# A change to a kernel

A Trainium2 kernel in Tile. Each change is traced through the code before it is run; then its result is given, and at the end why.

## The inputs

From the reference program:

~~~python
D_MODEL = 1024
BATCH = 1
SEQ = 1024
DEPTH = 1
EPS = 1e-6
GMLP_WIDTH = 768
GMLP_GROUPS = 4
GMLP_GROUP_DIM = GMLP_WIDTH // GMLP_GROUPS
GMLP_CHUNK = 128
HEAD_DIM = 64
HEADS_PER_GROUP = 4
DILATED_GROUPS = ((128, 1), (512, 4), (2048, 16))
N_ATTN_GROUPS = 3
N_ATTN_HEADS = N_ATTN_GROUPS * HEADS_PER_GROUP
ATTN_WIDTH = N_ATTN_HEADS * HEAD_DIM
ATTN_OUT_WIDTH = HEADS_PER_GROUP * HEAD_DIM
ATTN_BLOCK = 128
ROPE_THETA = 500000.0
ROT_DIM = HEAD_DIM // 4
N_BRANCHES = 2
IN_WIDTH = 2 * GMLP_WIDTH + 3 * ATTN_WIDTH + N_BRANCHES * D_MODEL
D_FF = 2816
CONV_WIDTH = 3
kernel_name = "hybrid_gmlp_dilated_attn_convffn"
_drawn_inputs = setup_inputs
def setup_inputs(seed: int = 0) -> dict:
    key = jax.random.key(seed)
    ks = jax.random.split(key, 16)
    f32 = jnp.float32
    nrm = lambda k, shape, scale: jax.random.normal(k, shape, f32) * scale
    return {
        "x": nrm(ks[0], (BATCH, SEQ, D_MODEL), 1.0),
        "positions": jnp.broadcast_to(jnp.arange(SEQ, dtype=jnp.int32), (BATCH, SEQ)),
        "mix_norm_g": 1.0 + nrm(ks[1], (DEPTH, D_MODEL), 0.02),
        "w_in": nrm(ks[2], (DEPTH, D_MODEL, IN_WIDTH), D_MODEL ** -0.5),
        "gmlp_norm_g": 1.0 + nrm(ks[3], (DEPTH, GMLP_WIDTH), 0.02),
        "w_spatial": nrm(ks[4], (DEPTH, GMLP_GROUPS, GMLP_CHUNK, GMLP_CHUNK), GMLP_CHUNK ** -0.5),
        "b_spatial": 1.0 + nrm(ks[5], (DEPTH, GMLP_GROUPS, GMLP_CHUNK), 0.1),
        "w_branch_a": nrm(ks[6], (DEPTH, GMLP_WIDTH, D_MODEL), GMLP_WIDTH ** -0.5),
        "w_branch_b": nrm(ks[7], (DEPTH, ATTN_OUT_WIDTH, D_MODEL), ATTN_OUT_WIDTH ** -0.5),
        "w_out": nrm(ks[8], (DEPTH, D_MODEL, D_MODEL), D_MODEL ** -0.5),
        "ffn_norm_g": 1.0 + nrm(ks[9], (DEPTH, D_MODEL), 0.02),
        "w_up": nrm(ks[10], (DEPTH, D_MODEL, 2 * D_FF), D_MODEL ** -0.5),
        "conv_w": nrm(ks[11], (DEPTH, CONV_WIDTH, D_FF), CONV_WIDTH ** -0.5),
        "conv_b": nrm(ks[12], (DEPTH, D_FF), 0.01),
        "w_down": nrm(ks[13], (DEPTH, D_FF, D_MODEL), D_FF ** -0.5),
        "final_norm_g": 1.0 + nrm(ks[14], (D_MODEL,), 0.02),
    }
def setup_inputs(seed=0):
    import zlib
    import numpy as np
    out = dict(_drawn_inputs(seed))
    spreads = {}
    factors = {'mix_norm_g': 4.562,
     'gmlp_norm_g': 8.0,
     'ffn_norm_g': 11.238,
     'conv_b': 31.624,
     'final_norm_g': 8.244}
    for name, (base, spread) in spreads.items():
        noise = np.random.default_rng([zlib.crc32(name.encode()), seed]).standard_normal(out[name].shape)
        drawn = base * np.exp(spread * noise) if base else spread * noise
        out[name] = __import__('jax').numpy.asarray(drawn.astype(out[name].dtype))
    for name, factor in factors.items():
        out[name] = (out[name] * factor).astype(out[name].dtype)
    return out
~~~

## The kernel

This version passes the check below. Parts that the changes do not touch are left out, as marked.

~~~python
from contextlib import ExitStack
from fractions import Fraction
import numpy as np
import concourse.bass as bass
import concourse.tile as tile
from concourse import mybir
from concourse._compat import with_exitstack
from concourse.masks import make_identity
F32 = mybir.dt.float32
F32R = mybir.dt.float32r
BF16 = mybir.dt.bfloat16
I32 = mybir.dt.int32
# ... lines 13 to 21 left out
HALF = 512
# ... lines 23 to 27 left out
NFF = DFF // P
# ... lines 29 to 37 left out
def inv_two_pi_parts(n):
# ... lines 39 to 43 left out
    for i in range(n):
        unit = Fraction(1, 2 ** (14 + 12 * i))
        c = (rest / unit).__floor__()
        parts.append(float(c * unit))
        rest -= c * unit
    return parts
def input_pairs():
# ... lines 51 to 55 left out
    for p in range(3):
        pairs.append(("zv", p))
# ... lines 58 to 65 left out
    for dt in (0, 1, 2, 3, "zu", 4, 5, 6, 7):
        if dt == "zu":
            for p in range(3):
                pairs.append(("zu", p))
                cols += run(OFF_U + 256 * p, 256)
        else:
            pairs.append(("ga", dt))
# ... lines 73 to 93 left out
):
# ... lines 95 to 118 left out
    QK = KT // 2
    NK = NFF // 2
# ... lines 121 to 134 left out
    def to_parts(hi, lo, src, lo_eng):
        nc.scalar.activation(hi, src, AF.Copy)
        fn = lambda: lo_eng.tensor_tensor(lo, src, f32(hi), ALU.subtract)
        if written[0] and lo_eng is nc.vector:
            waiting.append(fn)
        else:
            fn()
    def low(n):
        for _ in range(min(n, len(waiting))):
            waiting.pop(0)()
    def write_order():
        stack = ExitStack()
        stack.enter_context(
            tc.manual_schedule(engines={mybir.EngineType.DVE, mybir.EngineType.Activation})
        )
        written[0] = True
        return stack
    def end_order(stack):
        low(len(waiting))
        written[0] = False
        stack.close()
    def rms_scale(name, src, width, junk):
# ... lines 157 to 159 left out
        nc.gpsimd.tensor_scalar(me, ms, 1.0 / width, EPS, ALU.mult, ALU.add)
# ... lines 161 to 163 left out
    def load_broadcast(dst, src):
        nc.sync.dma_start(dst, src.partition_broadcast(P).rearrange("q o d -> q (o d)"))
    clock = [0]
    pending = {}
    def after(lag, fn):
        pending.setdefault(clock[0] + lag, []).append(fn)
    def tick():
        clock[0] += 1
        for fn in pending.pop(clock[0], []):
            fn()
    def drain():
        while pending:
# ... lines 176 to 179 left out
    def left_parts(rows_of, name, src, part):
        arena, row = rows_of[name]
        for kt in range(QK):
            t = left[name, kt] = two(arena, row + kt)
            c = part * HALF + kt * P
            hi, lo = (t[:, a].rearrange("p (b t) -> p b t", b=4) for a in range(2))
            to_parts(hi, lo, src[:, :, c : c + P], nc.vector)
    PAIRS, _ = input_pairs()
    NP_IN = len(PAIRS)
# ... lines 189 to 192 left out
    cxp = cx_stack.enter_context(tc.tile_pool(name="cxp", bufs=1))
# ... lines 194 to 198 left out
    C = [cpool.tile([P, 2, 1024], F32, name=f"C{i}") for i in range(2)]
    C.append(cxp.tile([P, 2, 1024], F32, name="C2"))
# ... lines 201 to 211 left out
    def weight_sums(st_a, st_v, t3s, key, name, t3_tile, sum_eng):
        if name == "P6":
            b11, b12, b22 = (flat(x) for x in (st_a[:, :QK], st_v[:, :QK], st_v[:, QK:]))
            t3s[key] = t3_tile()
            sum_eng.tensor_tensor(t3s[key], b22, b12, ALU.subtract)
            nc.vector.tensor_tensor(b12, b12, b11, ALU.subtract)
            nc.vector.tensor_tensor(b11, b22, b12, ALU.subtract)
        elif name == "P4":
            b21, t2 = flat(st_a[:, QK:]), flat(st_a[:, :QK])
            sum_eng.tensor_tensor(b21, b21, t2, ALU.subtract)
    def weight_src(st_a, st_v, t3s, key, name):
        if name == "P7":
            return t3s.pop(key).rearrange("p (k c) -> p k c", k=QK)
        st = st_a if name in ("P1", "P2", "P6", "P4") else st_v
        return st[:, QK:] if name in ("P2", "P4", "P3") else st[:, :QK]
# ... lines 227 to 233 stand in the diff
            raws[n, 0], raws.get((n, 1)), in_t3, n, name,
            lambda: wt.tile([P, HALF], F32, name=f"wt3_{n}", tag="t3", bufs=1), nc.vector,
        )
    def in_split(n, name):
        i = counts["in_op"]
        counts["in_op"] += 1
        op = G1[:, 4 + i % OPS_IN, :].rearrange("p (a k c) -> p a k c", a=2, k=QK)
        src = weight_src(raws[n, 0], raws.get((n, 1)), in_t3, n, name)
        in_ops[n, name] = op
        return (
            lambda: nc.scalar.activation(op[:, 0], src, AF.Copy),
            lambda: nc.vector.tensor_tensor(op[:, 1], src, f32(op[:, 0]), ALU.subtract),
        )
    def in_op(n, name):
        if (n, name) not in summed:
# ... lines 249 to 255 stand in the diff
    in_order += [(FIRST + 1, name) for name in ("P2", "P6", "P7", "P5", "P4", "P3")]
    for n in range(FIRST + 2, NP_IN):
        in_order += [(n, name) for name in ("P1", "P6", "P2", "P7", "P5", "P4", "P3")]
    in_ready = {"load": 0, "op": 0}
    def in_ahead(i, far, look):
        while in_ready["load"] < min(i + far, len(in_order)):
            n, name = in_order[in_ready["load"]]
            if name == "P1" or name == "P6":
                in_load(n, int(name == "P6"))
            in_ready["load"] += 1
        while in_ready["op"] < min(i + look, len(in_order)):
# ... lines 267 to 273 stand in the diff
    def x_half(kt, h):
        return X[:, kt, h * HALF : (h + 1) * HALF]
    def load_x(h, kts):
        for kt in kts:
            nc.sync.dma_start(x_half(kt, h), xt[kt, :, h * HALF : (h + 1) * HALF])
    rows_of = [
        [C[2][:, 0], C[2][:, 1], YC[:, 0], YC[:, 1]], [C[1 + b // 2][:, b % 2] for b in range(4)]
    ]
# ... lines 282 to 288 left out
    def load_lead(kt, cs=slice(0, HALF)):
# ... lines 290 to 294 left out
    for kt in range(1, KT):
# ... lines 296 to 308 left out
        for _ in range(n):
# ... lines 310 to 318 left out
    def root(h):
        me = small.tile([P, 4], F32, name=f"me_x{h}", tag="me4", bufs=2)
        rs = rss[h] = small.tile([P, 4], F32, name=f"rs_x{h}", tag="rs4", bufs=2)
        for cs in (slice(0, 3), slice(3, 4)):
            n = cs.stop - cs.start
            nc.gpsimd.tensor_scalar(me[:, cs], mss[h][:, cs], 1.0 / D, EPS, ALU.mult, ALU.add)
            nc.gpsimd.tensor_tensor(rs[:, cs], me[:, cs], mhalf.to_broadcast([P, n]), ALU.pow)
    dgs = [YC[:, i, upper] for i in range(2)]
    def diagonal(h):
        for b in range(4):
            dg, rs = dgs[h][:, b * P : (b + 1) * P], rss[h][:, b : b + 1]
            nc.vector.tensor_scalar(dg, ident, rs, (-1.0, 1.0)[h], ALU.mult, ALU.mult)
# ... lines 331 to 343 left out
    def in_left(name, k):
        arena, row = IN_ROWS[name]
        for kt in (2 * k, 2 * k + 1):
            left[name, kt] = two(arena, row + kt)
        rows = arena[:, row + 2 * k : row + 2 * k + 2, :]
        hi, lo = rows[:, :, lower], rows[:, :, upper]
        src = Z[:, 2 * k : 2 * k + 2] if name == "S1" else pair_of(k, *QUARTERS[name])
        if name in NEGATED:
            return (
                lambda: nc.scalar.activation(hi, src, AF.Copy, scale=-1.0),
                lambda: nc.vector.scalar_tensor_tensor(
                    lo, src, -1.0, f32(hi), ALU.mult, ALU.subtract
                ),
            )
        return (
            lambda: nc.scalar.activation(hi, src, AF.Copy),
            lambda: nc.vector.tensor_tensor(lo, src, f32(hi), ALU.subtract),
# ... lines 361 to 363 left out
    def both(*items):
        for item in items:
            for fn in item:
                fn()
    U_ROWS = {(0, 0): (R, 4), (0, 1): (R, 8), (1, 0): (G1, 0), (1, 1): (G0, 4)}
    raw_x = {}
    def raw_left(h, kt, n=2):
# ... lines 371 to 375 left out
        hi, lo = rows[:, :, lower], rows[:, :, upper]
        return (
            lambda: nc.scalar.activation(hi, xs, AF.Copy),
            lambda: nc.vector.tensor_tensor(lo, xs, f32(hi), ALU.subtract),
        )
    def scale_x(h, kt, bc):
        xs = x_half(kt, h)
        nc.vector.scalar_tensor_tensor(xs, xs, chan[:, kt : kt + 1], bc, ALU.mult, ALU.mult)
# ... lines 384 to 411 left out
    LEFT = {"P1": "A11", "P2": "A12", "P6": "S2", "P7": "S3", "P5": "S1", "P4": "A22", "P3": "S4"}
    SHARED = {"P2": "P1", "P4": "P7", "P3": "P5"}
    in_banks = {}
    held = []
    def in_product(n, name):
# ... lines 417 to 419 left out
        elif name == "P1" or n >= 3:
# ... lines 421 to 424 left out
        op = in_ops.pop((n, name))
        for i, (w, a, kt) in enumerate(HIGH_FIRST):
# ... lines 427 to 434 left out
        if (n, name) == (FIRST, "P4"):
            held.append(lambda: in_evict(n, name, acc))
        else:
            in_evict(n, name, acc)
            while held:
                held.pop()()
    def in_evict(n, name, acc):
        kind, _ = PAIRS[n]
        func = FUNC.get(kind, AF.Copy)
        src = in_turn(n, acc)
        c11, c12, c21, c22 = (c_half(n, i, h) for h in range(2) for i in range(2))
        add = nc.vector.tensor_tensor
# ... lines 447 to 450 left out
        if name == "P1":
            nc.scalar.activation(c12, src, AF.Copy)
        elif name == "P6":
            add(c12, c12, src, ALU.add)
        elif name == "P2":
            nc.scalar.activation(c11, src, func)
            in_final(n, 0, 0)
        elif name == "P7":
            add(c22, c12, src, ALU.add)
        elif name == "P5":
            add(c22, c22, src, ALU.add)
            final(1, 1, c22)
        elif name == "P4":
# ... lines 464 to 470 left out
    def lead_op(kt, a, cs=slice(0, HALF)):
        arena, row = LEAD_ROWS[kt // QK]
        return two(arena, row + kt % QK)[:, a, cs]
    def lead_parts(kt, cs=slice(0, HALF)):
        hi, lo, src = lead_op(kt, 0, cs), lead_op(kt, 1, cs), lead_w[kt][:, cs]
        gain = chan[:, kt : kt + 1]
        return (
            lambda: nc.scalar.activation(hi, src, AF.Copy, scale=gain),
            lambda: nc.vector.scalar_tensor_tensor(
                lo, src, gain, f32(hi), ALU.mult, ALU.subtract
            ),
        )
    def lead_pass(b, kt, p, cs=slice(0, HALF)):
# ... lines 484 to 496 left out
    def lead_step(blocks, kt, cs=slice(0, HALF)):
# ... lines 498 to 511 left out
    def in_final(n, i, h):
        kind, p = PAIRS[n]
        ct = c_tile(n)
        hs = slice(h * HALF, (h + 1) * HALF)
        if kind == "zv":
            if (i, h) in ((0, 1), (1, 0)):
                for bb in range(2):
                    after(5 + bb if h else 4 + bb, lambda b=4 * h + 2 * bb: turn_v(ct, b))
# ... lines 520 to 523 left out
        elif kind == "qa":
            if (i, h) == (1, 0):
                turned(n)
                for r, o in ((0, "q"), (64, "k")):
                    nc.sync.dma_start(qkd[p, o][64:128, :], ct[r : r + 64, 1, :])
        elif kind == "qc":
            if (i, h) == (1, 0):
                for t, o in enumerate("qk"):
                    nc.sync.dma_start(qkd[p, o][128:256, :], ct[:, t, :])
        elif kind == "v":
            if (i, h) == (1, 0):
                attention(p, ct)
        elif kind == "ga":
            nc.sync.dma_start(gated[i, p, :, hs], ct[:, i, hs])
# ... lines 538 to 544 stand in the diff
            o = (b + k // 2) * P
            nc.tensor.transpose(pt[:, k * P : (k + 1) * P], ct[:, k % 2, o : o + P], ident)
        nc.scalar.activation(
            zv["V"][:, b : b + 2], pt.rearrange("p (b c) -> p b c", b=2), AF.Copy
        )
    ms_lead = small.tile([P, NB], F32, name="ms_lead", tag="ms8", bufs=1)
    def square_lead(bs):
        junk = tr_tile(f"sq_{bs[0]}")
# ... lines 553 to 557 left out
        nc.gpsimd.tensor_scalar(ms, ms, 1.0 / GW, EPS, ALU.mult, ALU.add)
    def norm_v(b):
# ... lines 560 to 563 left out
        nc.gpsimd.tensor_scalar(me, ms, 1.0 / GW, None, ALU.mult)
# ... lines 565 to 567 left out
        def scale():
            for t in (lead_value(b), v):
                nc.vector.tensor_scalar(t, t, rs, None, ALU.mult)
        after(2, scale)
    def spatial(b):
# ... lines 573 to 581 left out
        for c in order:
# ... lines 583 to 586 left out
            if c % 3 == 1:
                for s in range(2):
                    hs = slice(s * 64, s * 64 + 64)
                    nc.tensor.matmul(
                        acc[hs], v[:, hs], wspT[:, (c * 2 + s) // 3, :], start=True, stop=True
# ... lines 592 to 594 left out
        for c in order:
            v, acc = place(c)
            nc.vector.scalar_tensor_tensor(
                v, acc, chan[:, 8 + c : 9 + c], b_bc[:, c, :], ALU.mult, ALU.add
# ... lines 599 to 630 left out
    def turned(n):
# ... lines 632 to 635 left out
        def rope():
            _, g = PAIRS[n]
            for h in range(2):
                def part(ap):
                    hs = slice(h * HALF, (h + 1) * HALF)
                    if not g:
                        return ap[:, hs]
# ... lines 643 to 645 left out
                nc.vector.tensor_tensor(part(sw), part(sw), sin, ALU.mult)
                nc.vector.tensor_tensor(part(t), part(t), cos, ALU.mult)
# ... lines 648 to 657 left out
    class Attend:
# ... lines 659 to 668 left out
        def load(self):
            got = []
            for o in "qk":
# ... lines 672 to 676 left out
                got.append(t)
            self.q_raw, self.k_raw = got
        def turn(self):
            qs = self.qs = at.tile([P, NH, P], F32R, name=f"qs_{self.name}", tag="qs", bufs=1)
            nc.scalar.activation(qs, self.q_raw, AF.Copy)
            nc.vector.tensor_tensor(
                qs[64:P], self.q_raw[64:P], f32(qs[64:P]), ALU.subtract
            )
            to_parts(kring[:, self.slot, 0], kring[:, self.slot, 1], self.k_raw, nc.vector)
        def score(self):
# ... lines 687 to 689 left out
            for h in range(NH):
                dst = sc[:, h % 2, h // 2, :]
                if self.has_prev:
                    for part in range(2):
                        keys = kring[:, s0 : s1 + 1 : s1 - s0, part, h, :]
                        nc.tensor.matmul(
                            dst, self.qs[:, h, :], keys, start=part == 0, stop=part == 1
                        )
                else:
                    nc.tensor.matmul(dst, self.qs[:, h, :], kring[:, s0, :, h, :], start=True, stop=True)
            lo = 0 if self.has_prev else P
# ... lines 701 to 715 left out
            for h in range(NH):
                nc.vector.tensor_tensor_reduce(
                    out=pr_t[:, h, lo:256],
                    in0=sc[:, h % 2, h // 2, 0 : 256 - lo],
# ... lines 720 to 728 left out
            nc.vector.tensor_scalar(nm, mx, -0.125, None, ALU.mult)
            for h in range(NH):
                nc.scalar.activation(
                    pr_t[:, h, lo:256], pr_t[:, h, lo:256], AF.Exp,
# ... lines 733 to 735 left out
        def turn_p(self):
            pT = at.tile([P, NH * 2, P], F32, name=f"pT_{self.name}", tag="pT", bufs=1)
            for q in range(0, len(self.blocks), 4):
# ... lines 739 to 743 left out
                dst = pT[:, q : q + 4, :]
                src = pp.rearrange("p (i t) -> p i t", i=4)
                if q == 0:
                    nc.scalar.activation(dst, src, AF.Copy)
                else:
                    nc.vector.tensor_copy(dst, src)
# ... lines 750 to 767 left out
        def combine(self, pu):
            T, st = self.T, self.st
            others = []
            for g in (1, 2):
                t = at.tile([P, UW], F32, name=f"ld_{g}_{T}", tag=f"ld{g}", bufs=1)
                nc.sync.dma_start(t, scratch[g][T * P : (T + 1) * P, :])
                others.append(t)
# ... lines 775 to 783 left out
            for g in range(3):
                nc.vector.tensor_tensor(w[:, g, :], nmin, nms[g], ALU.subtract)
            nc.scalar.activation(w, w, AF.Exp)
            for g in range(3):
                nc.vector.tensor_tensor(wd[:, g, :], w[:, g, :], dens[g], ALU.mult)
# ... lines 789 to 792 left out
            nc.vector.tensor_tensor(w, w, zb, ALU.mult)
# ... lines 794 to 798 left out
            nc.vector.tensor_tensor(v4(yb), v4(pu), wb(0), ALU.mult)
            for g in (1, 2):
                o = others[g - 1]
                nc.gpsimd.tensor_tensor(v4(o[:, 0:256]), v4(o[:, 0:256]), wb(g), ALU.mult)
# ... lines 803 to 821 left out
    def attention(g, ct):
        vts = {}
        def turn_v(T):
            pt = tr_tile(f"avt_{g}_{T}")
            for i in range(2):
                nc.tensor.transpose(
                    pt[:, i * P : (i + 1) * P], ct[:, i, T * P : (T + 1) * P], ident
# ... lines 829 to 835 left out
    def open_attention():
# ... lines 837 to 852 left out
                out=m, in_=m, compare_op=ALU.is_ge, fill=NEG,
                base=0, pattern=[[-1, P]], channel_multiplier=1,
            )
        def parity_mask():
            pg = tr_tile("pg")
            nc.tensor.matmul(pg[:, :P], sign, sign, start=True, stop=True)
            nc.vector.tensor_scalar(mask2, pg[:, :P], 1.0, -0.5 * NEG, ALU.subtract, ALU.mult)
            causal(mask2)
# ... lines 861 to 867 stand in the diff
    def wd_load(kt):
        if kt < NK:
            for j in range(2):
                for k in range(2):
                    t = wd.tile([P, HALF], F32, name=f"wd{j}{k}_{kt}", tag=f"wd{j}{k}")
                    nc.sync.dma_start(t, w_quarter(j, k, kt))
                    wd_raw[kt, j, k] = t
    def wd_sums(kt):
# ... lines 876 to 888 stand in the diff
            t = two(R, 8 * h + c)
            to_parts(t[:, 0], t[:, 1], ya[:, c, hs] if c < NCT else YC[:, c - NCT, hs], nc.vector)
    wstaged, wunits, gates, merged = {}, {}, {}, {}
    def load_b(dt):
        st, cs = wstaged[dt], slice(dt * P, (dt + 1) * P)
        nc.sync.dma_start(st[:, 0:6, :], wa_t[:, :, cs])
        nc.sync.dma_start(st[:, 6:8, :], wb_t[:, :, cs])
# ... lines 896 to 899 left out
    def prep_b(dt):
        if dt < KT:
            his, los = [], []
            for hf in range(2):
                if dt < 2:
                    i = counts["in_op"]
                    counts["in_op"] += 1
                    arena, row = G1, 4 + i % OPS_IN
                else:
                    arena, row = WB_ROWS[dt][hf]
                op = arena[:, row, :].rearrange("p (a k c) -> p a k c", a=2, k=QK)
                hi, lo = op[:, 0], op[:, 1]
                to_parts(hi, lo, wstaged[dt][:, hf * 4 : hf * 4 + 4, :], nc.vector if dt < 2 else nc.gpsimd)
# ... lines 913 to 922 stand in the diff
            t = ps_x.tile([P, 2, HALF], F32, name=name, tag="sc")
            rot_halves.extend((t[:, 1], t[:, 0]))
        return rot_halves.pop()
    def beginning():
        nc.scalar.dma_start(chan, per_channel)
        chain, wide, turns = rot_tables(
            nc, lent, [[YC[:, i, lower], YC[:, i, upper]] for i in range(2)],
            rot_bank, ident, pos, YC,
        )
        def some(n):
            for _ in range(min(n, len(chain))):
                chain.pop(0)()
        halves, first, then = (slice(0, 256), slice(256, HALF)), range(4), range(4, 8)
# ... lines 936 to 938 left out
        for cs in halves:
            lead_step(first, 0, cs)
        for kt in range(1, QK):
            both(raw_left(0, kt, 1))
            both(lead_parts(kt))
            lead_step(first, kt)
# ... lines 945 to 949 left out
        lead_step(first, 4)
        lead_step(first, 5)
# ... lines 952 to 959 left out
        for p in range(3):
            if p == 1:
                bc0 = spread(0)
            for b in first:
# ... lines 964 to 966 left out
        for b in first:
# ... lines 968 to 975 left out
        for kt in range(KT):
# ... lines 977 to 988 left out
        for hi, _ in a11:
# ... lines 990 to 998 left out
        for _, lo in a11:
            lo()
        for hi, _ in a12:
# ... lines 1002 to 1006 left out
        for _, lo in a12:
            lo()
        in_ahead(0, 9, 2)
        s2 = left_of("S2")
        square_lead(first)
        s2[0][0]()
        lead_step(then, 6)
        in_sums(FIRST, "P6")
        p6 = in_split(FIRST, "P6")
        in_ready["op"] += 1
        x_sum(2, 1)
        in_product(FIRST, "P1")
# ... lines 1019 to 1023 left out
        in_sums(FIRST, "P4")
# ... lines 1025 to 1027 left out
        for hi, _ in s3:
# ... lines 1029 to 1034 left out
    def split_of(n, name):
        late[n, name] = in_split(n, name)
        in_ready["op"] += 1
    def meanwhile(i):
        if i == 0:
            split_of(FIRST, "P7")
            late[FIRST, "P7"][0]()
# ... lines 1042 to 1047 left out
            late[FIRST, "P7"][1]()
            s3[1][1]()
            in_ahead(0, 9, 5)
        elif i == 2:
            for b in (4, 5):
                lead_final(b)
            split_of(FIRST, "P4")
            late[FIRST, "P4"][0]()
            for _, lo in late["S1"]:
                lo()
            for hi, _ in a22:
                hi()
        elif i == 3:
            late[FIRST, "P4"][1]()
            for _, lo in a22:
                lo()
# ... lines 1064 to 1066 left out
            split_of(FIRST + 1, "P1")
            late[FIRST + 1, "P1"][0]()
        elif i == 4:
            late[FIRST + 1, "P1"][1]()
            split_of(FIRST, "P3")
            for fn in late[FIRST, "P3"]:
                fn()
            for _, lo in late["S4"]:
                lo()
# ... lines 1076 to 1082 left out
        elif i == 6:
            in_sums(FIRST + 1, "P6")
            split_of(FIRST + 1, "P6")
            late[FIRST + 1, "P6"][0]()
        elif i in (7, 8, 9, 10):
            if i == 7:
                late[FIRST + 1, "P6"][1]()
                in_ahead(i, 9, 4)
                in_sums(FIRST + 1, "P4")
# ... lines 1092 to 1094 left out
        elif i == 12:
            some(99)
            for fn in wide[:4]:
                fn()
        elif i == 13:
            for fn in wide[4:10]:
                fn()
        elif i == 14:
            for fn in wide[10:]:
                fn()
        elif i in (15, 16, 17, 18):
            turns.pop(0)()
    ordered = ExitStack()
    ordered.enter_context(
        tc.manual_schedule(engines={mybir.EngineType.DVE, mybir.EngineType.Activation})
    )
# ... lines 1111 to 1116 stand in the diff
            for c in range(2 * PAIRS[n][1], 2 * PAIRS[n][1] + 2):
                nc.sync.dma_start(ya[:, c, :], mixd[c])
        if i:
            in_product(n, name)
        if (n, name) == (FIRST + 1, "P5"):
            sums_ahead(i)
        meanwhile(i)
        if i == ORDERED:
            ordered.close()
        if n == 2 and name == "P3":
# ... lines 1127 to 1130 left out
        if PAIRS[n] == ("v", GROUPS[0]) and name == "P6":
            while pending:
                tick()
            zv_stack.close()
            cx_stack.close()
            open_attention()
        if PAIRS[n] == ("ga", 3) and name == "P3":
            drain()
            at_stack.close()
            ps_x_stack.close()
# ... lines 1141 to 1163 stand in the diff
    b_stack, wp_stack, c_stack = ExitStack(), ExitStack(), ExitStack()
    big = ctx.enter_context(tc.tile_pool(name="big", bufs=1, reuse_waits="tile"))
    Y = big.tile([P, 8, 1024], F32, name="Y")
    tp = b_stack.enter_context(tc.tile_pool(name="tp", bufs=4, reuse_waits="tile"))
    leadp = c_stack.enter_context(tc.tile_pool(name="leadp", bufs=1, reuse_waits="tile"))
    lead = leadp.tile([P, 3, 1024], F32R, name="lead", tag="lead")
    wp = wp_stack.enter_context(tc.tile_pool(name="wp", bufs=4, reuse_waits="tile"))
# ... lines 1171 to 1192 left out
        for n, kt in enumerate(kts):
# ... lines 1194 to 1205 left out
    osum = {n: dram.tile([P, QK, HALF], F32, name=f"o{n}") for n in ("T1", "T2", "T3", "T4")}
# ... lines 1207 to 1213 left out
    def wo_sums(kt):
        b11, b12, b21, b22 = wo_quarters(kt)
        for dst, a, b, op in (
            (b22, b22, b12, ALU.subtract), (b12, b12, b11, ALU.subtract),
            (b11, b22, b11, ALU.add), (b21, b21, b11, ALU.subtract),
        ):
            nc.vector.tensor_tensor(dst, a, b, op)
        for n, t in (("T3", b22), ("T1", b12), ("T2", b11), ("T4", b21)):
# ... lines 1222 to 1228 left out
    def mix_sums(kt):
        a11, a12, a21, a22 = (mix_quarter(i, j, kt) for i in range(2) for j in range(2))
        tt, sub = nc.vector.tensor_tensor, ALU.subtract
# ... lines 1232 to 1240 left out
    OSEQ = ("P1", "P2", "P6", "P5", "P3", "P7", "P4")
    B_OF = {"P1": "B11", "P2": "B21", "P6": "T2", "P7": "T3", "P5": "T1", "P4": "T4", "P3": "B22"}
# ... lines 1243 to 1273 left out
    def merge(dt, h, pa, pb):
        gt = gates[dt, h]
        nc.vector.tensor_tensor(gt[:, 0, :], gt[:, 0, :], pa, ALU.mult)
        nc.vector.tensor_tensor(gt[:, 1, :], gt[:, 1, :], pb, ALU.mult)
        i, j, kt = h, dt // QK, dt % QK
# ... lines 1279 to 1289 left out
    for dt in range(LAST_B):
        if dt > 0:
            prep_b(dt + 1)
# ... lines 1293 to 1302 left out
    last_b = write_order()
    prep_b(KT - 1)
# ... lines 1305 to 1324 left out
    for fn in (s1, s3, s2):
        fn()
# ... lines 1327 to 1350 left out
    for kt in range(3):
# ... lines 1352 to 1363 left out
    gsum = {n: dram.tile([NK, P, HALF], F32, name=f"g{n}") for n in ("S1", "S2", "S3")}
# ... lines 1365 to 1376 left out
    order = [(ff, name) for name in ("P1", "P2") for ff in LEADS]
    order += [(ff, name) for ff in LEADS[:2] for name in ("P6", "P7", "P5", "P4", "P3")]
    for ff in range(3, NFF):
        ahead = [(ff + 1, "P1"), (ff + 1, "P2")] if ff < NFF - 1 else []
        order += [(ff, "P6"), *ahead[:1], (ff, "P7"), (ff, "P5"), *ahead[1:], (ff, "P4"), (ff, "P3")]
    last_p2 = order.index((NFF - 1, "P2"))
    plain_rows = {(0, 0): (R, 4), (0, 1): (R, 5), (1, 0): (R, 6), (1, 1): (R, 7)}
    def up_row(ff, name):
        i = order.index((ff, name))
# ... lines 1386 to 1390 left out
    def up_op(ff, name):
        if name == "P5":
# ... lines 1393 to 1397 left out
        lo_eng = nc.vector if name in ("P2", "P5", "P4") or (ff in LEADS and name == "P1") else free
        weight_op(
            upst[ff, 0], upst.get((ff, 1)), t3s, ff, name, lambda: temp(f"t3_{ff}"),
# ... lines 1401 to 1404 left out
    def up_ahead(loads, opened):
        while ready["load"] < min(loads, len(order)):
            ff, name = order[ready["load"]]
            if name in ("P1", "P6"):
                up_load(ff, int(name == "P6"))
            ready["load"] += 1
        while ready["op"] < min(opened, len(order)):
# ... lines 1412 to 1418 left out
    def turn_h(b, bank):
        xn = xns.pop(b)
        for c in range(2):
# ... lines 1422 to 1427 left out
            dst = Y[:, b, c * HALF : (c + 1) * HALF] if c or b < 4 else s3[:, b - 4, :]
            nc.vector.tensor_tensor(
                dst.rearrange("p (k t) -> p k t", k=4),
                pt.rearrange("p (k t) -> p k t", k=4),
                gain.unsqueeze(2).to_broadcast([P, 4, P]),
                ALU.mult,
# ... lines 1434 to 1437 left out
    def out_ahead(loads, opened):
        while out_done["load"] < min(loads, 14):
# ... lines 1440 to 1444 left out
        while out_done["op"] < min(opened, 28):
# ... lines 1446 to 1450 left out
    def out_bank(name, blk):
        if blk == 3:
            return tr_tile(f"wo_{name}_{blk}")
        if name in ("P1", "P5"):
# ... lines 1455 to 1468 left out
    def scale_h(b):
        xn = xns[b] = [temp(f"xn_{b}_{c}") for c in range(2)]
        nc.scalar.activation(xn[0], Y[:, b, lower], AF.Copy, scale=scales[b])
        nc.vector.tensor_scalar(xn[1], Y[:, b, upper], scales[b], None, ALU.mult)
    def out_result(name, blk, acc):
        q11, q12, q21, q22 = quarters(blk)
        tt = nc.vector.tensor_tensor
        if name == "P1":
            nc.scalar.activation(q22, acc, AF.Copy)
        elif name == "P2":
            tt(q11, q11, acc, ALU.add)
            square_h(blk, 0)
        elif name == "P6":
            tt(q22, q22, acc, ALU.add)
            tt(q21, q21, q22, ALU.add)
        elif name == "P5":
# ... lines 1485 to 1487 left out
        elif name == "P3":
# ... lines 1489 to 1493 left out
        elif name == "P7":
# ... lines 1495 to 1505 left out
        kt = s % QK
# ... lines 1507 to 1516 left out
    own = s3 = junk = None
# ... lines 1518 to 1520 left out
    for kt in range(4):
        residual(0, 0, kt)
    out_ahead(4, 4)
    for j, name in enumerate(OSEQ):
# ... lines 1525 to 1529 left out
        for n in range(4):
# ... lines 1531 to 1537 left out
            low(BEFORE.get(s, 9))
            if name == "P1":
                for blk in range(3) if n == 2 else range(n, n + n // 3):
                    out_result(name, blk, accs[blk])
                if n == 3:
                    own = leadp.tile([P, 6, HALF], F32, name="own", tag="lead")
                    s3, junk = own[:, 0:4, :], own[:, 4, 0 : HALF // 2].bitcast(BF16)
# ... lines 1545 to 1549 left out
            out_ahead((s + 4) // 2 + 3, 28 if name == "P7" else 4 * (j + 1) + min(4, n + 2))
            if name == "P2":
# ... lines 1552 to 1558 left out
            if name == "P6" and n == 0:
# ... lines 1560 to 1572 left out
            low(AFTER.get(s, 0))
# ... lines 1574 to 1586 left out
    ge_first = [own[:, 5], own[:, 4]]
# ... lines 1588 to 1599 left out
    def end_taps(cv, src, ff, edge):
        for j, o in ((1, 1), (0, 2)):
            nc.vector.scalar_tensor_tensor(
                cv[:, o:], src[:, : HALF - o], cw(j, ff), cv[:, o:], ALU.mult, ALU.add
            )
            if edge is not None:
                nc.vector.scalar_tensor_tensor(
                    cv[:, :o], edge[:, 2 - o :], cw(j, ff), cv[:, :o], ALU.mult, ALU.add
# ... lines 1608 to 1610 left out
    def sums_load(ff):
        if NK <= ff < NFF:
            nc.sync.dma_start(spare[ff % 3], gd[ff - NK, :, upper])
    def sums_g(ff):
        t, g0, g1 = spare[ff % 3], ge_of(ff, 0), ge_of(ff, 1)
        if ff < NK:
            nc.vector.tensor_tensor(t, g0, g1, ALU.subtract)
            nc.sync.dma_start(gsum["S3"][ff], t)
        else:
            nc.vector.tensor_tensor(t, t, g1, ALU.add)
            nc.sync.dma_start(gsum["S1"][ff - NK], t)
# ... lines 1622 to 1625 left out
    def plain_product_up(h, which, beside):
# ... lines 1627 to 1631 left out
        for n in range(KT):
# ... lines 1633 to 1639 left out
            for fn in beside.get(n, ()):
                fn()
        return acc
    def up_product(ff, name, beside=None):
        opened = name not in SHARED
        if name == "P1":
# ... lines 1646 to 1651 left out
        op = ops.pop((ff, name))
        for i, (w, a, kt) in enumerate(HIGH_FIRST):
# ... lines 1654 to 1663 left out
        add = nc.vector.tensor_tensor
        if name == "P1":
            t1s[ff] = temp(f"t1_{ff}")
            nc.scalar.activation(t1s[ff], acc, AF.Copy)
        elif name == "P2":
# ... lines 1669 to 1671 left out
        elif name == "P6":
            add(u2, t1s.pop(ff), acc, ALU.add)
        elif name == "P7":
# ... lines 1675 to 1677 left out
        elif name == "P5":
            add(v, v, acc, ALU.add)
        elif name == "P4":
            add(c21, u2, acc, ALU.add)
            convolve(ge1, c21, ff, edges.pop(ff), beside)
            nc.gpsimd.tensor_tensor(ge1, ge1, v, ALU.mult)
            store_g(ff, 1, ge1)
        else:
            add(c12, u2, acc, ALU.add)
            nc.gpsimd.tensor_tensor(ge0, ge0, c12, ALU.mult)
            store_g(ff, 0, ge0)
    SEQ = ("P1", "P6", "P2", "P7", "P5", "P4", "P3")
    A_OF = {
        "P1": ("A11",), "P2": ("A12",), "P6": ("S1", "A11"), "P7": ("S3",), "P5": ("S1",),
        "P4": ("A22",), "P3": ("A12", "S2"),
    }
    SLOT_ROWS = (12, 14, 0, 2, 4, 6, 8, 10)
    steps = [(j, kt) for j in range(7) for kt in range(NK)]
# ... lines 1696 to 1698 left out
    def left_quarter(a, kt):
# ... lines 1700 to 1702 left out
        return gd[j * NK + kt, :, i * HALF : (i + 1) * HALF]
    def down_load(s):
        j, kt = steps[s]
        b = B_OF[SEQ[j]]
        b_src = wsum[b][kt] if b in wsum else w_quarter(int(b[1]) - 1, int(b[2]) - 1, kt)
        got = []
        for n, src in [(a, left_quarter(a, kt)) for a in A_OF[SEQ[j]]] + [("b", b_src)]:
            t = dr.tile([P, HALF], F32, name=f"d{n}_{j}_{kt}", tag="raw")
            nc.sync.dma_start(t, src)
            got.append(t)
        raw[s] = got
    def down_op(s):
        j, kt = steps[s]
        row = SLOT_ROWS[s % 8]
        op = R[:, row : row + 2, :].rearrange("p o (a c) -> p o a c", a=2)
        a, *less, b = raw.pop(s)
        for t in less:
            nc.vector.tensor_tensor(a, a, t, ALU.subtract)
        if SEQ[j] == "P6":
# ... lines 1722 to 1725 left out
    def down_ahead(loads, opened):
        while done["op"] < min(opened, len(steps)):
            down_op(done["op"])
            done["op"] += 1
        while done["load"] < min(loads, len(steps)):
            down_load(done["load"])
            done["load"] += 1
    def sums_h(b):
        tt, sub = nc.vector.tensor_tensor, ALU.subtract
# ... lines 1735 to 1742 left out
    def beginning_up():
# ... lines 1744 to 1761 left out
        tt(ge_of(0, 0), ge_of(0, 0), value0, ALU.mult)
        store_g(0, 0, ge_of(0, 0))
        (p4, q4, r4, s4), (p5, q5, r5, s5), (p6, q6, r6, s6), (p7, q7, r7, s7) = map(sums_h, range(4, 8))
        up_product(1, "P1")
        up_ahead(7, 4)
        for fn in (p4, p5, q4, p6, q5):
            fn()
        low(1)
        up_product(2, "P1")
        up_ahead(7, 5)
        for fn in (r4, p7, q6, r5):
            fn()
        low(1)
        up_product(3, "P1")
        up_ahead(7, 6)
        for fn in (q7, r6, s4, r7):
            fn()
        low(1)
        left_parts(UP_ROWS, "S2", Y[:, 0:4], 0)
        for ff in LEADS:
            up_product(ff, "P2")
        for fn in (s5, s6, s7):
            fn()
# ... lines 1785 to 1794 left out
        end_taps(ge_of(0, 1), gate1, 0, edges.pop(0))
# ... lines 1796 to 1801 left out
        tt(ge_of(0, 1), ge_of(0, 1), value1, ALU.mult)
# ... lines 1803 to 1805 left out
        up_product(1, "P6")
        low(1)
        up_product(1, "P7")
        up_ahead(17, 11)
        low(1)
        up_product(1, "P5")
        up_ahead(17, 12)
        first_taps(1, lambda: up_ahead(17, 13))
        up_product(1, "P4", lambda: up_ahead(17, 14))
        low(1)
        up_product(1, "P3")
        sums_g(0)
        up_ahead(17, 15)
        up_product(2, "P6")
        low(1)
        up_product(2, "P7")
        up_ahead(18, 16)
        up_product(2, "P5")
# ... lines 1824 to 1826 left out
        up_product(2, "P4", lambda: up_ahead(20, 19))
        low(1)
        up_ahead(20, 20)
        up_product(2, "P3")
        low(1)
        up_product(3, "P6")
        up_ahead(24, 21)
        up_product(4, "P1")
        low(1)
        first_taps(3, lambda: up_ahead(24, 22))
        up_product(3, "P7")
        low(1)
        up_ahead(24, 23)
        up_product(3, "P5")
        up_ahead(24, 24)
        low(2)
        up_product(4, "P2", lambda: up_ahead(27, 26))
        low(2)
        up_product(3, "P4")
        up_product(3, "P3")
    def first_taps(ff, beside=None):
        keep_edge(ff, banks[ff, "P2"])
        convolve(ge_of(ff, 0), banks[ff, "P2"], ff, None, beside)
    beginning_up()
    OPEN = (0, 1, 2, 2, 2, 3, 4)
    for i, (ff, name) in enumerate(order):
        if i < 23:
            continue
        if i <= last_p2:
            up_ahead(i + 9, i + 4)
            if written[0] and name in ("P2", "P4"):
# ... lines 1858 to 1863 left out
            if i == last_p2:
                end_order(last_b)
        else:
            if i == last_p2 + 1:
                last_u = write_order()
            made = len(waiting)
            ahead = lambda: (up_ahead(i + 9, i + 4), down_ahead(2 * (i - last_p2 + 1), OPEN[i - last_p2 - 1]))
            if name == "P4":
# ... lines 1872 to 1876 left out
            if (ff, name) == (NFF - 1, "P5"):
# ... lines 1878 to 1884 left out
    def down_bank(j, blk):
# ... lines 1886 to 1888 left out
        if SEQ[j] in ("P1", "P5"):
            return acc_tile(name)
        return ps_d.tile([P, HALF], F32, name=name, tag="dn")
    CONTINUES = {"P2": "P1", "P4": "P7", "P3": "P5"}
    def down_step(accs, s, blk):
        j, kt = steps[s]
        for i, (w, a) in enumerate(PASSES):
            nc.tensor.matmul(
                accs[blk], dops[s][:, 0, a, blk * P : (blk + 1) * P], dops[s][:, 1, w, :],
                start=SEQ[j] not in CONTINUES and kt == 0 and i == 0,
                stop=kt == NK - 1 and i == 2,
# ... lines 1900 to 1911 left out
    def square(b, c):
# ... lines 1913 to 1917 left out
        if c == 0:
            nc.vector.tensor_tensor(Y[:, b, cs], Y[:, b, cs], final_bc[:, cs], ALU.mult)
# ... lines 1920 to 1928 left out
    def store_upper(b, rs, cs):
        nc.vector.scalar_tensor_tensor(
            Y[:, b, cs], Y[:, b, cs], rs, final_bc[:, cs], ALU.mult, ALU.mult
# ... lines 1932 to 1952 left out
    def down_done(name, blk, acc):
# ... lines 1954 to 1956 left out
        if name == "P1":
            nc.scalar.activation(q22, acc, AF.Copy)
        elif name == "P6":
# ... lines 1960 to 1962 left out
        elif name == "P2":
            tt(q11, q11, acc, ALU.add)
            square(blk, 0)
        elif name == "P7":
            tt(q22, q22, acc, ALU.add)
            tt(q22, q22, x22[blk], ALU.add)
        elif name == "P5":
            tt(q22, q22, acc, ALU.add)
            square(4 + blk, 1)
        elif name == "P4":
# ... lines 1973 to 1977 left out
        else:
            tt(q12, q12, acc, ALU.add)
            square(blk, 1)
            while finished:
                finished.pop(0)()
            if blk < 2:
                finished.append(finish_block(blk))
    banks_d, finished = {}, []
    s = 0
    for j, name in enumerate(SEQ):
# ... lines 1988 to 1992 left out
        together = NK if name != "P3" else NK - 4
        for kt in range(together):
# ... lines 1995 to 2004 left out
            if s == 6:
                end_order(last_u)
# ... lines 2007 to 2013 left out
        if name == "P3":
            last_d = write_order()
        for blk in range(4):
            for kt in range(together, NK):
                down_step(accs, s + kt - together, blk)
            down_done(name, blk, accs[blk])
    end_order(last_d)
# ... lines 2021 to 2023 left out
def finish_rms(nc, small, mhalf, sq, name, *last):
    me = small.tile([P, 3], F32, name=f"fm_{name}", tag="me")
    before = EPS
    for i, eng in enumerate((nc.gpsimd, *last)):
        eng.tensor_scalar(
            me[:, i : i + 1], sq[:, i : i + 1], 1.0 / D, before, ALU.mult, ALU.add
        )
        before = me[:, i : i + 1]
# ... lines 2032 to 2034 left out
def rot_tables(nc, lent, wides, bank, ident, pos, out):
# ... lines 2036 to 2046 left out
    def step(fn, *args):
        steps.append(lambda: fn(*args))
    def reduce(v):
        k = n[:, 0 : v.shape[1]]
        step(nc.vector.tensor_copy, k, v)
        step(nc.vector.tensor_tensor, v, v, k, ALU.subtract)
# ... lines 2053 to 2055 left out
    step(
# ... lines 2057 to 2060 left out
        ALU.mult,
    )
    def halves():
        nc.scalar.activation(a1.bitcast(F32R), ang, AF.Copy)
        nc.vector.tensor_tensor(a2, ang, a1, ALU.subtract)
    steps.append(halves)
# ... lines 2067 to 2123 left out
def kernel(**inputs):
# ... lines 2125 to 2129 left out
    for name in _INS:
        a = np.ascontiguousarray(laid[name])
        arrays[f"in_{name}_dram"] = a
        args.append(
            nc.dram_tensor(
# ... lines 2135 to 2137 left out
    for i, (shape, dtype) in enumerate(_OUTS):
        dt = mybir.dt.from_np(np.dtype(dtype))
        args.append(nc.dram_tensor(f"out_{i}_dram", shape, dt, kind="ExternalOutput").ap())
# ... lines 2141 to 2144 left out
~~~

## The check

Each version is built for the chip and then run in the instruction-level simulator with its race detector on. The run must end, and the outputs must be finite and agree with the reference within bounds. A version can fail by a data race, a semaphore race, a deadlock, NaN or inf, wrong values, a read of memory that it has not written, or a refusal by the build. The simulator fills memory that was never written with NaN and refuses most reads of bytes that still belong to an earlier tile. Tile gives a tile its slot at its first write; tiles of one tag take their slots in the order in which the code first writes them, while other ready work may be reordered; a deadlock over slots is found when the kernel is built. The race detector takes semaphore waits and drains, with what follows from them, as order. Queue order serves between TensorE's matmuls and transposes, except in the row-tile case below; on another engine it does not order a compute instruction's write after an earlier compute instruction's read, whatever the distance. It also counts as data races, when nothing orders them, two engines on one PSUM bank and 32-partition quadrant, reads included; two matmuls from different row tiles of one tiling mode into one bank and quadrant; and two Pool instructions in which different Q7 cores both read or both write the same 16 partitions, the cores being counted from each operand's start partition. A wait on an engine's compute instruction covers its earlier compute instructions. Most reads of SBUF or PSUM bytes last written under another tensor's name are refused, padding included.

## Change 1, to the kernel above

~~~diff
--- before.py
+++ after.py
@@ -227,7 +227,10 @@
     def weight_op(st_a, st_v, t3s, key, name, t3_tile, op, sum_eng, lo_eng):
         weight_sums(st_a, st_v, t3s, key, name, t3_tile, sum_eng)
         to_parts(op[0], op[1], weight_src(st_a, st_v, t3s, key, name), lo_eng)
-    summed = set()
+    summed, own, late_ops = set(), [], []
+    def run_late():
+        while late_ops:
+            late_ops.pop(0)()
     def in_sums(n, name):
         summed.add((n, name))
         weight_sums(
@@ -249,7 +252,10 @@
             in_sums(n, name)
         hi, lo = in_split(n, name)
         hi()
-        lo()
+        if own:
+            late_ops.append(lo)
+        else:
+            lo()
     ORDERED = 18
     in_order = [(FIRST, name) for name in ("P1", "P2", "P6", "P7", "P5", "P4")]
     in_order += [(FIRST + 1, "P1"), (FIRST, "P3")]
@@ -267,7 +273,7 @@
             in_op(*in_order[in_ready["op"]])
             in_ready["op"] += 1
     def sums_ahead(i):
-        if 7 < i <= ORDERED and in_order[in_ready["op"]] not in summed:
+        if (7 < i <= ORDERED or own and in_ready["op"] < len(in_order)) and in_order[in_ready["op"]] not in summed:
             in_sums(*in_order[in_ready["op"]])
     swap0 = wt.tile([P, S], F32, name="ones", tag="swap", bufs=1)
     ones, lent = swap0[:, 0:P], swap0[:, P:]
@@ -538,7 +544,8 @@
         else:
             c = 2 * p + i
             ys = ya[:, c, hs]
-            nc.vector.tensor_tensor(ys, ys, ct[:, i, hs], ALU.mult)
+            fn = lambda: nc.vector.tensor_tensor(ys, ys, ct[:, i, hs], ALU.mult)
+            late_ops.append(fn) if own else fn()
     def turn_v(ct, b):
         pt = tr_tile(f"vt_{b}")
         for k in range(4):
@@ -861,7 +868,7 @@
         causal(mask[:, P : 2 * P])
         after(8, parity_mask)
     wsum = {n: dram.tile([NK, P, HALF], F32, name=f"w{n}") for n in ("T1", "T2", "T3", "T4")}
-    wd_raw = {}
+    wd_raw, wd_pieces = {}, []
     wd = ya = None
     def w_quarter(j, k, kt):
         return w_down_t[:, j * NK + kt, k * HALF : (k + 1) * HALF]
@@ -876,13 +883,14 @@
         if not 0 <= kt < NK:
             return
         b11, b12, b21, b22 = (wd_raw.pop((kt, j, k)) for j in range(2) for k in range(2))
-        for dst, a, b, op in (
-            (b22, b22, b12, ALU.subtract), (b12, b12, b11, ALU.subtract),
-            (b11, b22, b11, ALU.add), (b21, b21, b11, ALU.subtract),
+        for n, dst, a, b, op in (
+            ("T3", b22, b22, b12, ALU.subtract), ("T1", b12, b12, b11, ALU.subtract),
+            ("T2", b11, b22, b11, ALU.add), ("T4", b21, b21, b11, ALU.subtract),
         ):
-            nc.vector.tensor_tensor(dst, a, b, op)
-        for n, t in (("T3", b22), ("T1", b12), ("T2", b11), ("T4", b21)):
-            nc.sync.dma_start(wsum[n][kt], t)
+            def piece(n=n, dst=dst, a=a, b=b, op=op):
+                nc.vector.tensor_tensor(dst, a, b, op)
+                nc.sync.dma_start(wsum[n][kt], dst)
+            wd_pieces.append(piece)
     def y_parts(h, cs):
         hs = slice(h * HALF, (h + 1) * HALF)
         for c in cs:
@@ -913,10 +921,15 @@
                 his.append(hi)
                 los.append(lo)
             wunits[dt] = (his, los)
+    LAST_Y = {
+        "P1": ((0, 0, 3),), "P6": ((0, 3, 5),), "P2": ((0, 5, 7),), "P7": ((0, 7, 8), (1, 0, 1)),
+        "P4": ((1, 1, 4),), "P3": ((1, 4, 8),),
+    }
     OWN = in_order.index((PAIRS.index(("ga", 3)), "P3"))
-    WD_STEPS = [OWN + 1 + k for k in (-1, 2, 7, 12, 17, 21, 24, 28, 31, 35, 38, 41)]
+    WD_PACE = "0 1010110 1010110 1011110 2022120 2022120 2022122 2".replace(" ", "")
     at_stack, zv_stack, ya_stack = ExitStack(), ExitStack(), ExitStack()
     ps_x_stack = ExitStack()
+    wd_step = 0
     rot_halves = []
     def rot_bank(name):
         if not rot_halves:
@@ -1111,6 +1124,14 @@
     some, steps_left, wide, turns, a22, s3 = beginning()
     for i, (n, name) in enumerate(in_order):
         in_ahead(i, 9, 4 if i > 7 else 0)
+        if i > OWN:
+            for _ in range(int((WD_PACE + "0" * 9)[i - OWN])):
+                wd_pieces.pop(0)()
+                if not wd_pieces and wd_step < NK:
+                    wd_sums(wd_step)
+                    wd_step += 1
+                    wd_load(wd_step)
+        run_late()
         if (n, name) != (FIRST + 1, "P5"):
             sums_ahead(i)
         if PAIRS[n][0] == "zu" and name == "P1":
@@ -1141,23 +1162,24 @@
             wd = ya_stack.enter_context(tc.tile_pool(name="wd", bufs=2, reuse_waits="tile"))
             yap = ya_stack.enter_context(tc.tile_pool(name="yap", bufs=1, reuse_waits="tile"))
             ya = yap.tile([P, NCT, S], F32, name="ya")
-            own = write_order()
+            own.append(write_order())
             written[0] = False
-        if i in WD_STEPS:
-            wd_load(WD_STEPS.index(i))
-            wd_sums(WD_STEPS.index(i) - 1)
+            wd_load(0)
+            wd_load(1)
+            wd_sums(0)
+            wd_step = 1
         if n == NP_IN - 1 and name == "P1":
             for dt in range(2):
                 wstaged[dt] = wt.tile([P, KT, P], F32, name=f"wbs_{dt}", tag="wr")
                 load_b(dt)
-        if n == NP_IN - 1 and name in ("P1", "P6", "P2", "P7"):
-            k = ("P1", "P6", "P2", "P7").index(name)
-            y_parts(k // 2, range(4 * (k % 2), 4 * (k % 2) + 4))
-        if n == NP_IN - 1 and name == "P5":
-            prep_b(0)
+        if n == NP_IN - 1:
+            for h, first, last in LAST_Y.get(name, ()):
+                y_parts(h, range(first, last))
+            if name == "P5":
+                prep_b(0)
     drain()
     prep_b(1)
-    end_order(own)
+    end_order(own[0])
     ya_stack.close()
     c_in.close()
     w_stack.close()
~~~

### Trace

1. Hunks in order.
 - `summed, own, late_ops` and `run_late`: a list that holds the manual-order stack, and a queue of deferred DVE closures.
 - `in_op`: once `own` is filled, `lo` (DVE, half of an operand row in G1) is deferred.
 - `sums_ahead`: also active once `own` is filled, on the staging tiles and tag `t3` (bufs=1).
 - `in_final`, zu branch: the `ya` multiply is deferred.
 - `wd_pieces`, `wd_sums`: each of four sums plus its store becomes a closure on tags `wd{j}{k}` (bufs=2) and DRAM `wsum`.
 - `LAST_Y`, `WD_PACE`: schedule constants; `wd_step`: a step counter.
 - Main loop: pieces are popped when `i > OWN`, then `run_late()`.
 - Opening block: `own.append(write_order())`, `wd_load(0)`, `wd_load(1)`, `wd_sums(0)`.
 - Last pair: `y_parts` is spread over six products. `end_order(own[0])` follows.

2. Does the name `own` clash? Later code sets `own = s3 = junk = None`, then a tile. `in_op`, `in_final` and `sums_ahead` share that variable, but their printed uses belong to the input phase, and `end_order(own[0])` comes before the rebinding. `[]` is falsy until the append. The new loop names `h, first, last` do not touch `n`, `name` or `i`, and `beginning` has its own `first`. No clash in the printed lines.

3. Does the pace string fit the loop? After `("ga", 3)` come zu 0..2 and ga 4..7, seven pairs of seven products, so `i - OWN` runs 1..49. `WD_PACE` has 1+42+1 = 44 characters, 53 with the zeros, so index 49 exists. Index 0 is never read and holds 0. The groups sum to 4, 4, 5, 9, 9, 11, then 2: running totals 4, 8, 13, 22, 31, 42, 44. NFF = 2816/128 = 22 and NK = 11, so 4*11 = 44 pieces are needed. The counts agree.

4. Can `pop(0)` meet an empty list? Start: four pieces for kt 0, `wd_step = 1`. The 4th pop empties the list, so `wd_sums(1)` refills, `wd_step` becomes 2 and `wd_load(2)` runs. Middle: the 20th pop calls `wd_sums(5)`, whose tiles were loaded at the 16th. Last: the 40th pop calls `wd_sums(10)`, and `wd_load(11)` does nothing because of `if kt < NK`. The 44th pop leaves the list empty with `wd_step == 11`, at `i - OWN` = 43, which is P1 of the last pair. A step of 2 that crosses a refill finds the refill already made. All eleven rows of each `wsum` are written before `ya_stack.close()`.

5. Slots of `wd{j}{k}`: kt 0 and 1 fill both. `wd_load(2)` comes after the four pieces and four stores of kt 0 have been written, so the release it waits on depends only on earlier instructions. DVE in written order meets the kt 2 pieces later still. Could the cycle close? Load kt+2 needs pieces kt, and pieces kt need load kt, issued earlier. No cycle.

6. Do the pieces compute the same values? T3: b22 = b22 - b12, stored. T1: b12 = b12 - b11. T2: b11 = b22 + b11. T4: b21 = b21 - b11 with the new b11. Order and destinations match the removed code, and the defaults `n=n, dst=dst, ...` bind per trip while `kt` is the argument of its own call. No piece overwrites a stored tile after its store: b22, b12, b11 and b21 are each written once. The stores read tracked tiles.

7. Deferred `lo`: is its source overwritten first? `in_ahead` at `i` opens the op at index i+3, with its sums if missing and `hi()`; `run_late()` then follows in the same trip, before `sums_ahead`. For P1, source `st_a[:, :QK]` (b11) is read by `lo` before the P6 sums write b11. For P2, source `st_a[:, QK:]` is read before the P4 sums change b21. For P5, b12 is written only by the P6 sums. For P7, the source is the `t3` tile, popped in `in_split` but held by the closure; the next `t3` tile comes with the next pair's P6 sums, four or more products later. The P1 case closes by `run_late()` standing above `sums_ahead(i)`; for the others the sums in question are made in other trips.

8. Does the product see a complete operand? The op opened at trip i is consumed by `in_product` at trip i+3, after its `lo` is written. Ring rows in G1 are claimed at the same trips as before, since `counts["in_op"]` is advanced in `in_split`, not in `lo`. The OPS_IN value is left out, but the claims do not move. An `in_load` in the same trip may want a slot whose old tile still awaits `lo`. Could that hang? `lo` reads the old raw tile and `hi`, and the DVE instructions ahead of it (wd pieces, sums, `ya` multiplies, evictions of earlier products and the like) rest on data loaded earlier. None needs the new load, so DMA merely waits.

9. New early sums: are the raws loaded? The next op index is i+4 and loads reach i+8. For P6, `in_load(n, 1)` ran when that index passed, so `raws.get((n, 1))` exists. P4 needs only `st_a`. Near the end `in_ready["op"] < len(in_order)` guards the index; the other arm `7 < i <= ORDERED` is only early. `summed` stops `in_op` from repeating a sum. A double subtraction is excluded.

10. Deferred `ya` multiply: it reads `ct[:, i, hs]` after the half is final. The printed evictions write c11 at P2 and finish c22 at P5; P7 reads c12 without writing it, and part of P4 and P3 is left out. The closure runs at the next trip. For the last half at P3, that is before `in_product` of the next pair's P1. `ya[:, c, :]` was loaded in the pair's P1 trip, before any multiply of that pair was queued. Arguments are locals of one `in_final` call, so late binding does no harm. zu 2 ends four pairs before `y_parts`, and no closure survives the loop: the last trip is a ga pair, which only stores, and its ops were opened and finished earlier.

11. `LAST_Y` coverage: half 0 gets 0-2, 3-4, 5-6, 7; half 1 gets 0, 1-3, 4-7. All sixteen R row pairs are written once. Is an R row overwritten while a product still needs it? The removed code wrote half 0 at P1 and P6 and half 1 at P2 and P7. Each new write comes at the same product or later (row 3 from P1 to P6, row 8 from P2 to P7, rows 12-15 from P7 to P3), so no overwrite moves earlier. The sources `ya` and `YC` remain open: `ya_stack.close()` and `w_stack.close()` follow the loop. Readers in the b phase come after the loop. Within P3's trip the DVE and ACT order is the written one, and `written[0] = False` makes `to_parts` immediate.

12. Legality: no new instruction form, no PSUM operand, no Pool work and no new tile. The same-engine DVE dependences (a piece's T1 then T2 through b11, and T2 then T4) need semaphores, since the Trainium skill (VectorE: DVE Perf Modes) says the DRAIN does not make a same-engine read-after-write safe; these are ordinary tile accesses, whose waits Tile generates.

13. Weighing: every moved access keeps its writer before its reader, and no slot wait points forward into DVE order. The riskiest is the deferred `lo` against in-place weight sums, closed by `run_late()` before `sums_ahead(i)`. Second is the piece count, closed by 44 = 4*NK. The remaining risk lies in left-out lines around the last pair. The forecast is a pass.

Verdict before the run: it passes the check (chance of passing: 91 in 100).

### Result

The version passed the check. It also gave the right result on a Trainium2 chip.

## Why change 1 passed

A near version produced NaN or inf:

~~~text
NonfiniteError: wT2_157 has 65536 nan elements, 100%
~~~

From that version to this one:

~~~diff
--- before.py
+++ after.py
@@ -922,6 +922,10 @@
                 los.append(lo)
             wunits[dt] = (his, los)
+    LAST_Y = {
+        "P1": ((0, 0, 3),), "P6": ((0, 3, 5),), "P2": ((0, 5, 7),), "P7": ((0, 7, 8), (1, 0, 1)),
+        "P4": ((1, 1, 4),), "P3": ((1, 4, 8),),
+    }
     OWN = in_order.index((PAIRS.index(("ga", 3)), "P3"))
-    WD_PACE = "0 1010110 1010110 1011110 2022110 2022110 2022111 20".replace(" ", "")
+    WD_PACE = "0 1010110 1010110 1011110 2022120 2022120 2022122 2".replace(" ", "")
     at_stack, zv_stack, ya_stack = ExitStack(), ExitStack(), ExitStack()
     ps_x_stack = ExitStack()
@@ -1121,7 +1125,14 @@
     for i, (n, name) in enumerate(in_order):
         in_ahead(i, 9, 4 if i > 7 else 0)
+        if i > OWN:
+            for _ in range(int((WD_PACE + "0" * 9)[i - OWN])):
+                wd_pieces.pop(0)()
+                if not wd_pieces and wd_step < NK:
+                    wd_sums(wd_step)
+                    wd_step += 1
+                    wd_load(wd_step)
+        run_late()
         if (n, name) != (FIRST + 1, "P5"):
             sums_ahead(i)
-        run_late()
         if PAIRS[n][0] == "zu" and name == "P1":
             for c in range(2 * PAIRS[n][1], 2 * PAIRS[n][1] + 2):
@@ -1158,20 +1169,13 @@
             wd_sums(0)
             wd_step = 1
-        if i > OWN:
-            for _ in range(int((WD_PACE + "0" * 9)[i - OWN])):
-                wd_pieces.pop(0)()
-                if not wd_pieces and wd_step < NK:
-                    wd_sums(wd_step)
-                    wd_step += 1
-                    wd_load(wd_step)
         if n == NP_IN - 1 and name == "P1":
             for dt in range(2):
                 wstaged[dt] = wt.tile([P, KT, P], F32, name=f"wbs_{dt}", tag="wr")
                 load_b(dt)
-        if n == NP_IN - 1 and name in ("P1", "P6", "P2", "P7"):
-            k = ("P1", "P6", "P2", "P7").index(name)
-            y_parts(k // 2, range(4 * (k % 2), 4 * (k % 2) + 4))
-        if n == NP_IN - 1 and name == "P4":
-            prep_b(0)
+        if n == NP_IN - 1:
+            for h, first, last in LAST_Y.get(name, ()):
+                y_parts(h, range(first, last))
+            if name == "P5":
+                prep_b(0)
     drain()
     prep_b(1)
~~~

The easiest break is the count of deferred pieces. `wd_sums` now only queues closures, and the digits of `WD_PACE` alone decide how many run. Rows 0 to 10 of four `wsum` tensors need 4*11 = 44. The passing string gives 4+4+5+9+9+11+2 = 44, ending at `i - OWN` = 43.

The near string gives 4+4+5+8+8+9+2+0 = 40. Its 40th pop queues `wd_sums(10)`, and those four closures are never popped, so row 10 of each `wsum` is never stored. In `SEQ`, P1 uses B11 and P6 uses T2, so T2 is the first `wsum` tensor that `down_load` reads. One row is 128*512 = 65536 elements, all NaN fill, which matches "wT2_157 has 65536 nan elements, 100%". That the row is row 10 follows from the count; the message does not print it.

The near version also calls `sums_ahead(i)` before `run_late()`. With P1 just opened, the P6 sums overwrite b11 (`st_a[:, :QK]`) before the deferred `lo` of P1 reads it, while `hi` holds the old value. That gives a wrong low part (not run alone). The passing order, `run_late()` first, prevents it.

The rules come from the code and from the check's NaN fill.

The trace in hindsight. The forecast was right. Steps 3 and 4 decided it: a digit sum of 44 against 4*11 pieces, with no pop on an empty list and the last pop at `i - OWN` = 43. Step 7 closed the other real risk, the in-place sums against the deferred `lo`. No step that carries the verdict is false. Step 12 errs in one detail: T1 only reads b11 and T2 then writes it, so that pair is a write after a read, which the read-after-write rule it cites does not cover. The read-after-write pairs are T3 then T2 through b22 and T2 then T4 through b11. Tile tracks both kinds, so the conclusion stands. Step 2 rested partly on the left-out lines not using `own`, step 8 on the unprinted OPS_IN, and step 10 on left-out parts of P4 and P3 in `in_evict`. Step 11 moved row writes only later, but its readers stand in left-out lines. The pass in the simulator settles these doubts for the checker, and the correct chip result adds that one run on trn2 was right.

To carry over. When direct work is turned into queued closures paced by a table, sum the table against the closures needed for every output row. Also check that each deferred read is flushed before the next in-place write of its source.
